# A change to a kernel

A Trainium2 kernel in Tile for eight cores. Each change is traced through the code before it is run; then its result is given, and at the end why.

## The inputs

From the reference program:

~~~python
D_MODEL = 2048
BATCH = 1
SEQ = 256
DEPTH = 2
N_A_LAYERS = DEPTH // 2
N_B_LAYERS = DEPTH - N_A_LAYERS
CONV_WIDTH = 31
CONV_DIM = D_MODEL
HEAD_DIM = 128
N_HEADS = D_MODEL // HEAD_DIM
ATTN_DIM = N_HEADS * HEAD_DIM
DILATED_GROUPS = ((128, 1), (512, 4), (2048, 16))
N_GROUPS = len(DILATED_GROUPS)
BLOCK = 128
N_BUCKETS = 32
MAX_EXACT = N_BUCKETS // 2
MAX_DISTANCE = 2048
EPS = 1e-6
kernel_name = "yoco_conformer_dilated_hybrid"
_drawn_inputs = setup_float32
def setup_float32(seed: int = 0) -> dict:
    key = jax.random.key(0)
    ks = jax.random.split(key, 16)
    f32 = jnp.float32
    D, E = D_MODEL, CONV_DIM
    nrm = lambda k, shape, scale: jax.random.normal(k, shape, f32) * scale
    return {
        "x": nrm(ks[0], (BATCH, SEQ, D), 1.0),
        "a_norm": 1.0 + nrm(ks[1], (N_A_LAYERS, D), 0.02),
        "a_w_in": nrm(ks[2], (N_A_LAYERS, D, 3 * E), D ** -0.5),
        "a_conv_w": nrm(ks[3], (N_A_LAYERS, CONV_WIDTH, E), CONV_WIDTH ** -0.5),
        "a_conv_b": nrm(ks[4], (N_A_LAYERS, E), 0.02),
        "a_ln_g": 1.0 + nrm(ks[5], (N_A_LAYERS, E), 0.02),
        "a_ln_b": nrm(ks[6], (N_A_LAYERS, E), 0.02),
        "a_w_out": nrm(ks[7], (N_A_LAYERS, E, D), E ** -0.5),
        "kv_norm": 1.0 + nrm(ks[8], (D,), 0.02),
        "w_kv": nrm(ks[9], (D, 2 * N_GROUPS * ATTN_DIM), D ** -0.5),
        "b_norm": 1.0 + nrm(ks[10], (N_B_LAYERS, D), 0.02),
        "b_w_in": nrm(ks[11], (N_B_LAYERS, D, (N_GROUPS + 1) * ATTN_DIM), D ** -0.5),
        "b_w_out": nrm(ks[12], (N_B_LAYERS, ATTN_DIM, D), ATTN_DIM ** -0.5),
        "rel_bias": nrm(ks[13], (N_BUCKETS, N_HEADS), 0.2),
        "final_norm": 1.0 + nrm(ks[14], (D,), 0.02),
    }
def setup_float32(seed=0):
    import zlib
    import numpy as np
    out = dict(_drawn_inputs(seed))
    spreads = {}
    factors = {'a_norm': 5.271,
     'a_conv_b': 3.67,
     'a_ln_g': 6.616,
     'a_ln_b': 7.917,
     'kv_norm': 8.0,
     'b_norm': 8.0,
     'rel_bias': 3.376,
     'final_norm': 2.785}
    for name, (base, spread) in spreads.items():
        noise = np.random.default_rng([zlib.crc32(name.encode()), seed]).standard_normal(out[name].shape)
        drawn = base * np.exp(spread * noise) if base else spread * noise
        out[name] = __import__('jax').numpy.asarray(drawn.astype(out[name].dtype))
    for name, factor in factors.items():
        out[name] = (out[name] * factor).astype(out[name].dtype)
    return out
def setup_inputs():
    return {k: jnp.asarray(v).astype(jnp.bfloat16) for k, v in setup_float32(0).items()}
~~~

## The kernel

This version passes the check below. Parts that the changes do not touch are left out, as marked.

~~~python
import math
import ml_dtypes
import numpy as np
from concourse import bass, mybir
BF = mybir.dt.bfloat16
HF = mybir.dt.float16
F32 = mybir.dt.float32
ACT = mybir.ActivationFunctionType
ALU = mybir.AluOpType
AX = mybir.AxisListType
ENG = mybir.EngineType
D = 2048
S = 256
KT = 16
TAPS = 31
PAD = TAPS - 1
EPS = 1e-6
HD = 128
NG = 3
NEG = -1.0e30
GROUP = [list(range(8))]
ALL = ("core_a", "core_b", "hbm")
def input_shard_spec():
    return {
# ... lines 25 to 32 left out
        "rel_bias": (None, ALL),
        "final_norm": (ALL,),
# ... lines 35 to 40 left out
def _tables():
    onehot = np.zeros((32, 384), np.float32)
    mask = np.zeros((2, NG, 384), np.float32)
# ... lines 44 to 49 left out
            mask[:, g, x] = 0.0 if ok else NEG
    return onehot, mask
def kernel(tc, ins, outs):
    nc = tc.nc
    onehot_np, mask_np = _tables()
    oh_d = nc.inline_tensor(onehot_np.astype(ml_dtypes.bfloat16), name="t5_onehot")
    mask_d = nc.inline_tensor(mask_np, name="dil_mask")
    jrev_d = nc.inline_tensor(np.ascontiguousarray(np.eye(128, dtype=np.float32)[::-1]).astype(ml_dtypes.bfloat16), name="jrev_c")
    with (
        tc.tile_pool(name="cst", bufs=1) as cst,
        tc.tile_pool(name="wts", bufs=8) as wts,
        tc.tile_pool(name="act", bufs=1) as sb,
        tc.tile_pool(name="tmp", bufs=2) as tmp,
        tc.tile_pool(name="drm", bufs=1, space=bass.MemoryType.DRAM) as drm,
        tc.tile_pool(name="ps", bufs=3, space=bass.MemoryType.PSUM) as ps,
        tc.tile_pool(name="psb", bufs=2, space=bass.MemoryType.PSUM) as psb,
        tc.tile_pool(name="pso", bufs=1, space=bass.MemoryType.PSUM) as pso,
    ):
        st_all = sb.tile([8, 2, 256], F32, name="st_all")
        y_all = sb.tile([128, 2, 8, 2, 128], HF, name="y_all")
        ss_all = sb.tile([8, 2, 128], F32, name="ss_all")
        xk_all = sb.tile([128, 2, 8, 2, 128], HF, name="xk_all")
        xb_all = sb.tile([128, 2, 8, 2, 128], HF, name="xb_all")
        o_all = y_all
        f_all = xk_all[:].rearrange("p h r c f -> p h r (c f)").bitcast(BF)
        fs_all = sb.tile([128, 2, 8, 1], F32, name="fs_all")
        with (
            tc.manual_schedule(engines={ENG.PE}),
            tc.collective(
                replica_groups=GROUP,
                shared_outs=[st_all[:], y_all[:], ss_all[:], xk_all[:], xb_all[:], fs_all[:]],
                sems=18,
            ) as cc,
        ):
            sems = list(cc.sems)
            def bcast(out_ap, in_ap, pattern):
                sem = sems.pop(0)
                inc = cc.remote_dma_broadcast_einops(out_ap, in_ap, remote_sem=sem, repeat=pattern)
                trig = cc.last_trigger
                cc.wait_inc(sem, inc, acquire=[out_ap])
                return trig
            def after(inst, dep):
                tc.add_manual_dep(
                    inst.ins,
                    dep.ins.name,
                    mybir.DependencyInfo(mybir.DependencyClass.Sync, mybir.DependencyReason.DATA),
                    reason="dma pacing",
                )
# ... lines 98 to 105 stand in the diff
            for ct in range(2):
                nc.scalar.dma_start(
                    out=rows[32 + 31 * ct:32 + 31 * ct + 31, :],
                    in_=ins["a_conv_w"][0, :, ct * 128:(ct + 1) * 128],
                )
            pid = nc.sync.partition_id()
            def wload(name, view, parts=2, dep=None):
                t = wts.tile([128, KT, 256], BF, tag="w", name=name)
                v = view.rearrange("(k p) e -> p k e", p=128)
                n = KT // parts
                for i in range(parts):
                    di = nc.sync.dma_start(out=t[:, i * n:(i + 1) * n, :], in_=v[:, i * n:(i + 1) * n, :])
                    if dep is not None:
                        after(di, dep)
                return t
            def colsl(w, part):
# ... lines 122 to 129 stand in the diff
            idf = cst.tile([128, 128], F32, name="idf")
            g.memset(idf[:], 1.0)
# ... lines 132 to 153 stand in the diff
            nc.vector.memset(epsb[:], EPS)
            mean_c = cst.tile([128, 1], BF, name="mean_c")
            nc.vector.memset(mean_c[:], 1.0 / D)
            mean_h = cst.tile([128, 1], HF, name="mean_h")
            nc.vector.memset(mean_h[:], 1.0 / D)
            ones8 = cst.tile([8, 128], F32, name="ones8")
            nc.vector.memset(ones8[:], 1.0)
            onesf = cst.tile([128, 128], F32, name="onesf")
            nc.vector.memset(onesf[:], 1.0)
            idh = cst.tile([128, 128], HF, name="idh")
            nc.vector.tensor_copy(idh[:], idf[:])
            idb = cst.tile([128, 128], BF, name="idb")
            nc.vector.tensor_copy(idb[:], idf[:])
            sc_bc = sb.tile([128, 2, 256], F32, name="sc_bc")
            sci_tok = sb.tile([128, 2], F32, name="sci_tok")
            pw = pso.tile([128, 512], F32, tag="po", name="pw")
            for i in range(9):
                nc.tensor.matmul(pw[:], wz_t[:, 0:128], wz_t[:], start=True, stop=True)
            def rstd_from(out, ms, tmp_tile):
                nc.scalar.activation(tmp_tile, ms, ACT.Ln, bias=epsb[:], scale=1.0)
                nc.scalar.activation(out, tmp_tile, ACT.Exp, scale=-0.5)
            def sigmoid(out, in_, w1, scale=-1.0):
                nc.scalar.activation(w1, in_, ACT.Exp, scale=scale)
# ... lines 177 to 186 stand in the diff
                    cs = slice(q * 512, (q + 1) * 512)
                    sq = tmp.tile([128, 512], BF, tag="sqj%d" % (q % 2), name="sq")
                    if q % 2 == 0:
                        nc.scalar.activation(
                            sq[:], xin[h][:, cs], ACT.Square, scale=D ** -0.5, accum_out=ssa[:, q:q + 1]
                        )
                    else:
                        nc.vector.scalar_tensor_tensor(
                            sq[:], xin[h][:, cs], 1.0 / D, xin[h][:, cs], ALU.mult, ALU.mult, accum_out=ssa[:, q:q + 1]
                        )
                ss = tmp.tile([128, 1], F32, tag="ss", name="ss")
# ... lines 198 to 280 stand in the diff
                    for i in range(TAPS):
                        nc.tensor.matmul(
                            p[:, ct, :],
                            dg[:, ct, i, :],
                            u[:, ct, h * 128 + i:h * 128 + i + 128],
                            start=(i == 0),
                            stop=(i == TAPS - 1),
                        )
                for ct in range(2):
                    nc.vector.tensor_scalar(c_sb[:, h, ct, :], p[:, ct, :], cb(ct), None, ALU.add)
                    nc.scalar.activation(csq[:, h, ct, :], p[:, ct, :], ACT.Square, bias=cb(ct))
            def stats(h):
                p = pso.tile([128, 512], F32, tag="po", name="pst")
                for ct in range(2):
                    nc.tensor.matmul(p[0:1, 0:128], mean_h[:], c_sb[:, h, ct, :], start=(ct == 0), stop=(ct == 1))
                for ct in range(2):
                    nc.tensor.matmul(p[0:1, 128:256], mean_c[:], csq[:, h, ct, :], start=(ct == 0), stop=(ct == 1))
                st = tmp.tile([1, 256], F32, tag="st", name="st")
                nc.vector.tensor_copy(st[:], p[0:1, 0:256])
                trig["e1%d" % h] = bcast(st_all[:, h, :], st[:], "R p f -> S (R p) f")
            def lnA(h):
                p = pso.tile([128, 2, 128], F32, tag="po", name="pl")
                nc.tensor.matmul(p[:].rearrange("p a b -> p (a b)"), ones8[:], st_all[:, h, :], start=True, stop=True)
# ... lines 304 to 325 stand in the diff
            bsrc = sb.tile([128, 2, 2, 128], HF, name="bsrc")
            def prep():
                for h in range(2):
                    dsc = tmp.tile([128, 2, 128], F32, tag="d", name="dsc")
                    for i in range(2):
                        nc.vector.tensor_scalar(dsc[:, i, :], idf[:], scs[h][:, i:i + 1], None, ALU.mult)
                    p = ps.tile([128, 512], F32, tag="pj", name="psc")
                    nc.tensor.matmul(p[:, 0:256], onesf[:], dsc[:].rearrange("p a b -> p (a b)"), start=True, stop=True)
                    nc.scalar.copy(sc_bc[:, h, :], p[:, 0:256])
                    pt = ps.tile([128, 4, 128], BF, tag="pj", name="pt")
# ... lines 336 to 361 stand in the diff
                        bsrc[:, h, ct, :], x1T[:, ct, hs], gb(ct), sc_bc[:, h, 0:128], ALU.mult, ALU.mult
                    )
                return sq
            def ssx(h, sq):
                p = pso.tile([128, 512], F32, tag="po", name="pss")
                for ct in range(2):
                    nc.tensor.matmul(p[0:1, 0:128], mean_c[:], sq[:, ct, :], start=(ct == 0), stop=(ct == 1))
                st = tmp.tile([1, 128], F32, tag="st3", name="st3")
                nc.vector.tensor_copy(st[:], p[0:1, 0:128])
                trig["e3s%d" % h] = bcast(ss_all[:, h, :], st[:], "R p f -> S (R p) f")
            rbc = sb.tile([128, S], F32, name="rbc")
            rtok = sb.tile([128, 2], F32, name="rtok")
            def rstdB(h):
                p = pso.tile([128, 512], F32, tag="po", name="pr")
                nc.tensor.matmul(p[:, 0:128], ones8[:], ss_all[:, h, :], start=True, stop=True)
                nc.tensor.matmul(p[:, 128:129], ss_all[:, h, :], ones8[:, 0:1], start=True, stop=True)
                l1 = tmp.tile([128, 129], F32, tag="l1", name="l1")
                rstd_from(l1[:], p[:, 0:129], l1[:])
                nc.vector.tensor_tensor(rtok[:, h:h + 1], l1[:, 128:129], sci_tok[:, h:h + 1], ALU.mult)
                nc.vector.tensor_tensor(rbc[:, h * 128:(h + 1) * 128], l1[:, 0:128], sc_bc[:, h, 128:256], ALU.mult)
            v_sb = sb.tile([128, 2, NG, 256], BF, name="v_sb")
            def mmV(gi, h):
                p = ps.tile([128, 512], F32, tag="pj", name="pV")
                for k in range(KT):
                    nc.tensor.matmul(
                        p[:, 0:256], xk_all[:, h, k // 2, k % 2, :], w_v[gi][:, k, :], start=(k == 0), stop=(k == KT - 1)
                    )
                return p
            def evV(gi, h, p):
                nc.scalar.mul(v_sb[:, h, gi, :], p[:, 0:256], rtok[:, h:h + 1])
            def projT(w, src, hd):
                p = ps.tile([128, 512], F32, tag="pj", name="pT")
                for k in range(KT):
                    nc.tensor.matmul(
                        p[:, 0:256],
                        w[:, k, hd * 128:(hd + 1) * 128],
                        src[:, :, k // 2, k % 2, :],
                        start=(k == 0),
# ... lines 400 to 462 stand in the diff
            szB = sb.tile([128, 2, S], F32, name="szB")
            y2 = sb.tile([128, 2, 2, 128], HF, name="y2")
            def projK(gi, hd):
                p = projT(w_k[gi], xk_all, hd)
                nc.vector.tensor_tensor(kT[:, hd, gi, :], p[:, 0:256], rbc[:], ALU.mult)
            def projQ(gi, hd):
                p = projT(w_q[gi], xb_all, hd)
                nc.vector.scalar_tensor_tensor(qT[:, hd, gi, :], p[:, 0:256], HD ** -0.5, rbc[:], ALU.mult, ALU.mult)
            def projZ(hd):
                p = projT(w_zb, xb_all, hd)
                zz = tmp.tile([128, S], F32, tag="zz", name="zz")
                nc.vector.tensor_tensor(zz[:], p[:, 0:256], rbc[:], ALU.mult)
                e = tmp.tile([128, S], F32, tag="ez", name="ez")
                sigmoid(e[:], zz[:], e[:])
                nc.vector.tensor_tensor(szB[:, hd, :], zz[:], e[:], ALU.mult)
            def att_s(hd, t):
                n = 128 * (t + 1)
                s = psb.tile([128, 1024], F32, tag="big", name="s")
                ts = slice(t * 128, (t + 1) * 128)
                banks = [[0, 1], [2]] if t == 1 else [[0, 1, 2]]
                for gs in banks:
                    lo, hi = gs[0], gs[-1] + 1
                    nc.tensor.matmul(s[:, lo * n:hi * n], jrev[:], brev[t][:, hd, lo:hi, :], start=True, stop=False)
                    for gi in gs:
                        nc.tensor.matmul(
                            s[:, gi * n:(gi + 1) * n], qT[:, hd, gi, ts], kT[:, hd, gi, 0:n], start=False, stop=(gi == gs[-1])
                        )
                sv = s[:, 0:NG * n]
                nm = tmp.tile([128, 1], F32, tag="nm", name="nm")
                nc.vector.reduce_max(nm[:], sv, axis=AX.X, negate=True)
                pe = tmp.tile([128, 768], BF, tag="pe", name="pe")
                den = tmp.tile([128, 1], F32, tag="den", name="den")
                nc.scalar.activation(pe[:, 0:NG * n], sv, ACT.Exp, bias=nm[:], accum_out=den[:])
                rd = tmp.tile([128, 1], F32, tag="rd", name="rd")
                nc.vector.reciprocal(rd[:], den[:])
                dr = tmp.tile([128, 128], BF, tag="dr", name="dr")
                nc.vector.tensor_scalar(dr[:], idb[:], rd[:], None, ALU.mult)
                return pe, dr
            def att_t(t, pe, dr):
                nblk = NG * (t + 1)
                ptp = psb.tile([128, 1024], F32, tag="big", name="ptp")
                for b in range(nblk):
                    nc.tensor.matmul(ptp[:, b * 128:(b + 1) * 128], pe[:, b * 128:(b + 1) * 128], dr[:], start=True, stop=True)
                pts = tmp.tile([128, 768], BF, tag="pts", name="pts")
                half = (nblk * 128) // 2
                nc.vector.tensor_copy(pts[:, 0:half], ptp[:, 0:half])
                nc.scalar.copy(pts[:, half:2 * half], ptp[:, half:2 * half])
                return pts
            def att_o(hd, t, pts, po):
                nb = t + 1
                for b in range(NG * nb):
                    gi, kb = b // nb, b % nb
                    nc.tensor.matmul(
                        po[:, t * 128:(t + 1) * 128],
                        v_sb[:, kb, gi, hd * 128:(hd + 1) * 128],
                        pts[:, b * 128:(b + 1) * 128],
                        start=(b == 0),
                        stop=(b == NG * nb - 1),
                    )
            def att_y(hd, t, po):
                ts = slice(t * 128, (t + 1) * 128)
                nc.vector.tensor_tensor(y2[:, t, hd, :], po[:, ts], szB[:, hd, ts], ALU.mult)
            def send_y(hd, t):
                bcast(o_all[:, t, :, hd, :], y2[:, t, hd, :], "R p f -> S p R f")
            x1r = sb.tile([128, 2, 256], F32, name="x1r")
            def x1tok(h):
                p = ps.tile([128, 512], F32, tag="pj", name="px")
# ... lines 530 to 536 stand in the diff
            for gi in range(NG):
                projQ(gi, 0)
            projK(0, 1)
            a00 = att_s(0, 0)
            a01 = att_s(0, 1)
            projK(1, 1)
            t00 = att_t(0, *a00)
            projK(2, 1)
            t01 = att_t(1, *a01)
            po = pso.tile([128, 512], F32, tag="po", name="po0")
            att_o(0, 0, t00, po)
            projQ(0, 1)
            att_o(0, 1, t01, po)
            projZ(0)
            for t in range(2):
                att_y(0, t, po)
                send_y(0, t)
            projQ(1, 1)
            projQ(2, 1)
            x1tok(0)
            x1tok(1)
            a10 = att_s(1, 0)
# ... lines 559 to 586 stand in the diff
                nc.scalar.activation(jk[:], x2[:, h, :], ACT.Square, scale=D ** -0.5, accum_out=fs[:, h, :])
                nc.vector.tensor_tensor(x2g[:, h, :], x2[:, h, :], gf[:], ALU.mult)
                bcast(fs_all[:, h], fs[:, h, :], "R p f -> S p R f")
                bcast(f_all[:, h], x2g[:, h, :], "R p f -> S p R f")
            o_d = outs[0].rearrange("o (t p) d -> p (o t) d", p=128)
            for h in range(2):
                sf = tmp.tile([128, 1], F32, tag="sf", name="sf")
                nc.vector.reduce_sum(sf[:], fs_all[:, h, :, 0], axis=AX.X)
                rstd_from(sf[:], sf[:], sf[:])
                ot = tmp.tile([128, 8, 256], BF, tag="xs", bufs=3, name="ot")
                nc.vector.tensor_scalar(ot[:], f_all[:, h], sf[:], None, ALU.mult)
                nc.sync.dma_start(out=o_d[:, h, :], in_=ot[:].rearrange("p r f -> p (r f)"))
~~~

## The check

Each version is built for the chip and then run in the instruction-level simulator with its race detector on. The run must end, and the outputs must be finite and agree with the reference within bounds. A version can fail by a data race, a semaphore race, a deadlock, NaN or inf, wrong values, a read of memory that it has not written, or a refusal by the build. The simulator fills memory that was never written with NaN and refuses most reads of bytes that still belong to an earlier tile. Tile gives a tile its slot at its first write; tiles of one tag take their slots in the order in which the code first writes them, while other ready work may be reordered; a deadlock over slots is found when the kernel is built. The race detector takes semaphore waits and drains, with what follows from them, as order. Queue order serves between TensorE's matmuls and transposes, except in the row-tile case below; on another engine it does not order a compute instruction's write after an earlier compute instruction's read, whatever the distance. It also counts as data races, when nothing orders them, two engines on one PSUM bank and 32-partition quadrant, reads included; two matmuls from different row tiles of one tiling mode into one bank and quadrant; and two Pool instructions in which different Q7 cores both read or both write the same 16 partitions, the cores being counted from each operand's start partition. A wait on an engine's compute instruction covers its earlier compute instructions. Most reads of SBUF or PSUM bytes last written under another tensor's name are refused, padding included.

## Change 1, to the kernel above

~~~diff
--- before.py
+++ after.py
@@ -98,8 +98,8 @@
             nc.scalar.preload_act_table_set("natural_log_exp_and_others")
             x_d = ins["x"].rearrange("o (t p) d -> p (o t) d", p=128)
             xin = [tmp.tile([128, D], BF, tag="xs", bufs=3, name="xin%d" % h) for h in range(2)]
-            for q in range(2):
-                nc.sync.dma_start(out=xin[0][:, q * 1024:(q + 1) * 1024], in_=x_d[:, 0, q * 1024:(q + 1) * 1024])
+            for q in range(4):
+                nc.sync.dma_start(out=xin[0][:, q * 512:(q + 1) * 512], in_=x_d[:, 0, q * 512:(q + 1) * 512])
             rows = cst.tile([128, 128], BF, name="rows")
             nc.vector.memset(rows[:], 0.0)
             nc.scalar.dma_start(out=rows[0:16, :], in_=ins["a_norm"][0, :].rearrange("(k p) -> k p", p=128))
@@ -122,8 +122,9 @@
                 return w[:, bass.ds(pid * 256 + part * D, 256)]
             a_w = ins["a_w_in"][0]
             w_b = wload("w_b", colsl(a_w, 1))
+            for q in range(2):
+                nc.sync.dma_start(out=xin[1][:, q * 1024:(q + 1) * 1024], in_=x_d[:, 1, q * 1024:(q + 1) * 1024])
             w_a = wload("w_a", colsl(a_w, 0))
-            nc.sync.dma_start(out=xin[1][:], in_=x_d[:, 1, :])
             w_z = wload("w_z", colsl(a_w, 2))
             w_oa = wload("w_oa", ins["a_w_out"][0])
             g = nc.gpsimd
@@ -132,22 +133,23 @@
             g.affine_select(
                 out=idf[:], in_=idf[:], compare_op=ALU.is_equal, fill=0.0, base=0, pattern=[[-1, 128]], channel_multiplier=1
             )
-            pidg = nc.gpsimd.partition_id()
+            rows_p = cst.tile([16, 128], BF, name="rows_p")
+            nc.vector.memset(rows_p[:], 0.0)
             for i, nm in enumerate(("a_conv_b", "a_ln_g", "a_ln_b", "kv_norm", "b_norm")):
                 v = ins[nm][0, :] if nm != "kv_norm" else ins[nm][:]
-                g.dma_start(out=rows[16 + 2 * i:18 + 2 * i, :], in_=v.rearrange("(k p) -> k p", p=128))
+                g.dma_start(out=rows_p[2 * i:2 + 2 * i, :], in_=v.rearrange("(k p) -> k p", p=128))
             xr = sb.tile([128, 2, 256], BF, name="xr")
-            g.dma_start(out=xr[:], in_=ins["x"][:, :, bass.ds(pidg * 256, 256)].rearrange("o (t p) d -> p (o t) d", p=128))
+            nc.sync.dma_start(out=xr[:], in_=ins["x"][:, :, bass.ds(pid * 256, 256)].rearrange("o (t p) d -> p (o t) d", p=128))
             oh = cst.tile([32, 384], BF, name="oh")
-            g.dma_start(out=oh[:], in_=oh_d[:, :])
+            nc.sync.dma_start(out=oh[:], in_=oh_d[:, :])
             rb = cst.tile([32, 2], BF, name="rb")
-            g.dma_start(out=rb[:], in_=ins["rel_bias"][:, :])
-            mk = cst.tile([2, NG, 384], F32, name="mk")
-            g.dma_start(out=mk[:], in_=mask_d[:, :, :])
+            nc.sync.dma_start(out=rb[:], in_=ins["rel_bias"][:, :])
+            mk = cst.tile([2 * NG, 384], F32, name="mk")
+            nc.sync.dma_start(out=mk[:], in_=mask_d.rearrange("a b f -> (a b) f"))
             gf = cst.tile([128, 256], BF, name="gf")
-            g.dma_start(out=gf[:], in_=ins["final_norm"][:].partition_broadcast(128))
+            nc.sync.dma_start(out=gf[:], in_=ins["final_norm"][:].partition_broadcast(128))
             jrev = cst.tile([128, 128], BF, name="jrev")
-            g.dma_start(out=jrev[:], in_=jrev_d[:, :])
+            nc.sync.dma_start(out=jrev[:], in_=jrev_d[:, :])
             wz_t = cst.tile([128, 512], BF, name="wz_t")
             nc.vector.memset(wz_t[:], 0.0)
             epsb = cst.tile([128, 1], F32, name="epsb")
@@ -177,10 +179,11 @@
                 nc.vector.tensor_scalar(w1, w1, 1e18, 1.0, ALU.min, ALU.add)
                 nc.scalar.activation(w1, w1, ACT.Ln)
                 nc.scalar.activation(out, w1, ACT.Exp, scale=-1.0)
-            prm_a = cst.tile([128, 16], F32, name="prm_a")
-            prm = cst.tile([128, 128], F32, name="prm")
+            prm_a = cst.tile([128, 96], F32, name="prm_a")
+            prm = cst.tile([128, 16], F32, name="prm")
             hT = sb.tile([128, 2, KT, 128], HF, tag="hT", name="hT")
             scs = []
+            rss = []
             def x_norm(h):
                 ssa = tmp.tile([128, 4], F32, tag="ssa", name="ssa")
                 for q in range(4):
@@ -198,83 +201,90 @@
                 nc.vector.reduce_sum(ss[:], ssa[:], axis=AX.X)
                 rs = tmp.tile([128, 1], F32, tag="rs", name="rs")
                 rstd_from(rs[:], ss[:], ss[:])
-                xs = tmp.tile([128, D], HF, tag="xs", bufs=3, name="xs")
-                for q in range(4):
-                    nc.vector.tensor_scalar(
-                        xs[:, q * 512:(q + 1) * 512], xin[h][:, q * 512:(q + 1) * 512], rs[:], None, ALU.mult
-                    )
+                dd = tmp.tile([128, 2, 128], BF, tag="dd", name="dd")
+                nc.vector.tensor_scalar(dd[:, 0, :], idf[:], rs[:], None, ALU.mult)
+                nc.vector.scalar_tensor_tensor(dd[:, 1, :], idf[:], rs[:], dd[:, 0, :], ALU.mult, ALU.subtract)
+                rss.append(rs)
+                return dd
+            def x_scale(h):
+                rs = rss[h]
                 sc = tmp.tile([128, 2], F32, tag="sc", name="sc")
                 nc.vector.tensor_scalar(sc[:, 0:1], rs[:], 1.0, None, ALU.min)
                 nc.vector.reciprocal(sc[:, 1:2], sc[:, 0:1])
                 nc.vector.tensor_copy(sci_tok[:, h:h + 1], sc[:, 1:2])
                 scs.append(sc)
-                return xs
-            def x_tr(h, xs):
+            def x_tr(h, dd):
                 for q in range(4):
-                    pt = ps.tile([128, 4, 128], HF, tag="pj", name="pt")
+                    pt = ps.tile([128, 4, 128], F32, tag="pj", name="pt")
                     for j in range(4):
                         k = q * 4 + j
-                        nc.tensor.transpose(pt[:, j, :], xs[:, k * 128:(k + 1) * 128], idh[:])
-                    if q % 2 == 1:
-                        for j in range(4):
-                            k = q * 4 + j
-                            nc.scalar.mul(hT[:, h, k, :], pt[:, j, :], prm_a[:, k:k + 1])
-                    else:
-                        nc.vector.tensor_tensor(
-                            hT[:, h, q * 4:q * 4 + 4, :],
-                            pt[:],
-                            prm_a[:, q * 4:q * 4 + 4].unsqueeze(2).to_broadcast([128, 4, 128]),
-                            ALU.mult,
-                        )
-            xs0 = x_norm(0)
+                        for i in range(2):
+                            nc.tensor.matmul(
+                                pt[:, j, :], xin[h][:, k * 128:(k + 1) * 128], dd[:, i, :], start=(i == 0), stop=(i == 1)
+                            )
+                    nc.vector.tensor_tensor(
+                        hT[:, h, q * 4:q * 4 + 3, :],
+                        pt[:, 0:3, :],
+                        prm_a[:, q * 4:q * 4 + 3].unsqueeze(2).to_broadcast([128, 3, 128]),
+                        ALU.mult,
+                    )
+                    nc.scalar.mul(hT[:, h, q * 4 + 3, :], pt[:, 3, :], prm_a[:, q * 4 + 3:q * 4 + 4])
+            dg = cst.tile([128, 2, TAPS, 128], BF, name="dg")
             pa = ps.tile([128, 512], BF, tag="pj", name="pa")
-            nc.tensor.transpose(pa[:, 0:16], rows[0:16, :], idb[0:16, 0:16])
-            nc.vector.tensor_copy(prm_a[:], pa[:, 0:16])
-            x_tr(0, xs0)
+            nc.tensor.transpose(pa[:, 0:96], rows[0:96, :], idb[0:96, 0:96])
+            nc.vector.tensor_copy(prm_a[:], pa[:, 0:96])
+            for ct in range(2):
+                g.affine_select(
+                    out=dg[:, ct],
+                    in_=prm_a[:, 32 + 31 * ct:63 + 31 * ct].unsqueeze(2).to_broadcast([128, TAPS, 128]),
+                    compare_op=ALU.is_equal,
+                    fill=0.0,
+                    base=0,
+                    pattern=[[0, TAPS], [-1, 128]],
+                    channel_multiplier=1,
+                )
+            x_tr(0, x_norm(0))
+            x_scale(0)
             u = sb.tile([128, 2, PAD + S], HF, name="u")
             nc.gpsimd.memset(u[:, :, 0:PAD], 0.0)
             szA = sb.tile([128, 2, S], F32, name="szA")
-            def projA(w, h):
+            def projA(w, h, mid=None):
                 p = ps.tile([128, 2, 128], F32, tag="pj", name="pA")
                 for ct in range(2):
                     for k in range(KT):
                         nc.tensor.matmul(
                             p[:, ct, :], w[:, k, ct * 128:(ct + 1) * 128], hT[:, h, k, :], start=(k == 0), stop=(k == KT - 1)
                         )
+                    if ct == 0 and mid is not None:
+                        mid()
                 return p
             def proj_b(h):
                 p = projA(w_b, h)
                 e = tmp.tile([128, 2, 128], F32, tag="eb", name="eb")
                 sigmoid(e[:], p[:], e[:])
                 return e
-            def proj_a(h, sg):
-                p = projA(w_a, h)
+            def proj_a(h, sg, mid=None):
+                p = projA(w_a, h, mid)
                 nc.vector.tensor_tensor(u[:, :, PAD + h * 128:PAD + (h + 1) * 128], p[:], sg[:], ALU.mult)
-            def proj_z(h):
-                p = projA(w_z, h)
+            def proj_z(h, mid=None):
+                p = projA(w_z, h, mid)
                 e = tmp.tile([128, 2, 128], F32, tag="eb", name="ez")
                 sigmoid(e[:], p[:], e[:])
                 nc.vector.tensor_tensor(szA[:, :, h * 128:(h + 1) * 128], p[:], e[:], ALU.mult)
             c_sb = sb.tile([128, 2, 2, 128], HF, name="c_sb")
             csq = sb.tile([128, 2, 2, 128], BF, name="csq")
             trig = {}
-            cb = lambda ct: prm[:, 16 + ct:17 + ct]
-            lg = lambda ct: prm[:, 18 + ct:19 + ct]
-            lb = lambda ct: prm[:, 20 + ct:21 + ct]
-            gk = lambda ct: prm[:, 22 + ct:23 + ct]
-            gb = lambda ct: prm[:, 24 + ct:25 + ct]
-            dg = cst.tile([128, 2, TAPS, 128], BF, name="dg")
+            cb = lambda ct: prm[:, 0 + ct:1 + ct]
+            lg = lambda ct: prm[:, 2 + ct:3 + ct]
+            lb = lambda ct: prm[:, 4 + ct:5 + ct]
+            gk = lambda ct: prm[:, 6 + ct:7 + ct]
+            gb = lambda ct: prm[:, 8 + ct:9 + ct]
+            nlb = lambda ct: prm[:, 10 + ct:11 + ct]
             def params():
                 pr = ps.tile([128, 512], BF, tag="pj", name="pr")
-                nc.tensor.transpose(pr[:, 0:128], rows[:], idb[:])
-                nc.vector.tensor_copy(prm[:], pr[:, 0:128])
-                for ct in range(2):
-                    for i in range(TAPS):
-                        wcol = prm[:, 32 + 31 * ct + i:33 + 31 * ct + i]
-                        if i % 2 == 0:
-                            nc.vector.tensor_scalar(dg[:, ct, i, :], idb[:], wcol, None, ALU.mult)
-                        else:
-                            nc.scalar.mul(dg[:, ct, i, :], idb[:], wcol)
+                nc.tensor.transpose(pr[:, 0:16], rows_p[:], idb[0:16, 0:16])
+                nc.vector.tensor_copy(prm[:], pr[:, 0:16])
+                nc.vector.tensor_scalar(prm[:, 10:12], prm[:, 4:6], -1.0, None, ALU.mult)
             def conv(h):
                 p = ps.tile([128, 2, 128], F32, tag="pj", name="pc")
                 for ct in range(2):
@@ -304,22 +314,28 @@
                 m2 = tmp.tile([128, 128], F32, tag="m2", name="m2")
                 nc.scalar.activation(m2[:], p[:, 0, :], ACT.Square)
                 d = tmp.tile([128, 2, 128], F32, tag="d", name="d")
-                nc.vector.tensor_tensor(
-                    d[:], c_sb[:, h, :, :], p[:, 0:1, :].to_broadcast([128, 2, 128]), ALU.subtract
-                )
                 va = tmp.tile([128, 128], F32, tag="va", name="va")
+                nc.vector.tensor_tensor(d[:, 0, :], c_sb[:, h, 0, :], p[:, 0, :], ALU.subtract)
                 nc.vector.tensor_tensor(va[:], p[:, 1, :], m2[:], ALU.subtract)
                 nc.vector.tensor_scalar(va[:], va[:], 0.0, None, ALU.max)
                 rstd_from(va[:], va[:], va[:])
-                nc.vector.tensor_tensor(d[:], d[:], va[:].unsqueeze(1).to_broadcast([128, 2, 128]), ALU.mult)
-                for ct in range(2):
-                    nc.vector.tensor_scalar(d[:, ct, :], d[:, ct, :], lg(ct), lb(ct), ALU.mult, ALU.add)
+                nc.vector.tensor_tensor(d[:, 1, :], c_sb[:, h, 1, :], p[:, 0, :], ALU.subtract)
                 e = tmp.tile([128, 2, 128], F32, tag="eb", name="ey")
-                sigmoid(e[:], d[:], e[:])
                 q = tmp.tile([128, 2, 128], F32, tag="q", name="q")
-                nc.vector.tensor_tensor(q[:], d[:], szA[:, :, h * 128:(h + 1) * 128], ALU.mult)
                 y = tmp.tile([128, 2, 128], HF, tag="y", name="y")
-                nc.vector.tensor_tensor(y[:], q[:], e[:], ALU.mult)
+                for ct in range(2):
+                    nc.vector.scalar_tensor_tensor(d[:, ct, :], d[:, ct, :], lg(ct), va[:], ALU.mult, ALU.mult)
+                    nc.scalar.activation(e[:, ct, :], d[:, ct, :], ACT.Exp, scale=-1.0, bias=nlb(ct))
+                for ct in range(2):
+                    nc.vector.tensor_scalar(e[:, ct, :], e[:, ct, :], 1e18, 1.0, ALU.min, ALU.add)
+                    nc.scalar.activation(e[:, ct, :], e[:, ct, :], ACT.Ln)
+                    nc.scalar.activation(e[:, ct, :], e[:, ct, :], ACT.Exp, scale=-1.0)
+                for ct in range(2):
+                    nc.vector.scalar_tensor_tensor(
+                        q[:, ct, :], d[:, ct, :], lb(ct), szA[:, ct, h * 128:(h + 1) * 128], ALU.add, ALU.mult
+                    )
+                for ct in range(2):
+                    nc.vector.tensor_tensor(y[:, ct, :], q[:, ct, :], e[:, ct, :], ALU.mult)
                 trig["e2%d" % h] = bcast(y_all[:, h], y[:], "R p c f -> S p R c f")
             x1T = sb.tile([128, 2, S], F32, name="x1T")
             xres = sb.tile([128, 2, S], F32, name="xres")
@@ -336,26 +352,27 @@
                     for ct in range(2):
                         nc.tensor.transpose(pt[:, ct, :], xr[:, h, ct * 128:(ct + 1) * 128], idb[:])
                     nc.vector.tensor_copy(xres[:, :, h * 128:(h + 1) * 128], pt[:, 0:2, :])
-            def outA(h):
+            def outA(h, mid=None):
                 hs = slice(h * 128, (h + 1) * 128)
                 ksrc = tmp.tile([128, 2, 128], HF, tag="ksrc", name="ksrc")
                 sq = tmp.tile([128, 2, 128], BF, tag="sqx", name="sqx")
-                p = ps.tile([128, 2, 128], F32, tag="pj", name="pO")
-                for ct in range(2):
+                for ct in range(2):
+                    p = ps.tile([128, 512], F32, tag="pj", name="pO")
                     for k in range(KT):
                         nc.tensor.matmul(
-                            p[:, ct, :],
+                            p[:, 0:128],
                             w_oa[:, k, ct * 128:(ct + 1) * 128],
                             y_all[:, h, k // 2, k % 2, :],
                             start=(k == 0),
                             stop=(k == KT - 1),
                         )
-                nc.vector.tensor_tensor(x1T[:, :, hs], p[:], xres[:, :, hs], ALU.add)
-                nc.scalar.activation(sq[:], x1T[:, :, hs], ACT.Square)
-                for ct in range(2):
+                    nc.vector.tensor_tensor(x1T[:, ct, hs], p[:, 0:128], xres[:, ct, hs], ALU.add)
                     nc.vector.scalar_tensor_tensor(
                         ksrc[:, ct, :], x1T[:, ct, hs], gk(ct), sc_bc[:, h, 0:128], ALU.mult, ALU.mult
                     )
+                    nc.scalar.activation(sq[:, ct, :], x1T[:, ct, hs], ACT.Square)
+                    if ct == 0 and mid is not None:
+                        mid()
                 trig["e3%d" % h] = bcast(xk_all[:, h], ksrc[:], "R p c f -> S p R c f")
                 for ct in range(2):
                     nc.vector.scalar_tensor_tensor(
@@ -400,63 +417,62 @@
                         stop=(k == KT - 1),
                     )
                 return p
-            sg0 = proj_b(0)
-            proj_a(0, sg0)
-            params()
-            xs1 = x_norm(1)
-            x_tr(1, xs1)
-            sg1 = proj_b(1)
-            conv(0)
-            proj_a(1, sg1)
-            stats(0)
-            prep()
-            proj_z(0)
-            lnA(0)
-            conv(1)
-            stats(1)
+            brev = []
+            def bias_tiles():
+                rb3 = cst.tile([32, 2, NG], BF, name="rb3")
+                nc.vector.tensor_copy(rb3[:], rb[:].unsqueeze(2).to_broadcast([32, 2, NG]))
+                pb = pso.tile([128, 512], F32, tag="po", name="pb")
+                nc.tensor.matmul(pb[0:2 * NG, 0:384], rb3[:].rearrange("p a b -> p (a b)"), oh[:], start=True, stop=True)
+                brow = cst.tile([2 * NG, 384], BF, name="brow")
+                nc.vector.tensor_tensor(brow[:], mk[:], pb[0:2 * NG, 0:384], ALU.add)
+                bd = drm.tile([2 * NG, 384], BF, name="bd")
+                g.dma_start(out=bd[:], in_=brow[:])
+                for t in range(2):
+                    n = 128 * (t + 1)
+                    bt = cst.tile([128, 2, NG, n], BF, name="brev%d" % t)
+                    src = bass.AP(bd[:].tensor, bd[:].offset + 128 * (1 - t), [[1, 128], [384, 6], [1, n]])
+                    g.dma_start(out=bt[:].rearrange("p a b f -> p (a b) f"), in_=src)
+                    brev.append(bt)
             w_kv = ins["w_kv"]
             b_w = ins["b_w_in"][0]
             w_v = [None] * NG
             w_k = [None] * NG
-            w_v[0] = wload("w_v0", colsl(w_kv, 1), dep=trig["e10"])
-            w_v[1] = wload("w_v1", colsl(w_kv, 3), dep=trig["e20"])
-            sq0 = outA(0)
-            proj_z(1)
+            w_v[0] = wload("w_v0", colsl(w_kv, 1))
+            sg0 = proj_b(0)
+            dd1 = x_norm(1)
+            proj_a(0, sg0)
+            x_tr(1, dd1)
+            x_scale(1)
+            sg1 = proj_b(1)
+            params()
+            conv(0)
+            proj_a(1, sg1, mid=lambda: stats(0))
+            w_v[1] = wload("w_v1", colsl(w_kv, 3), dep=trig["e10"])
+            bias_tiles()
+            prep()
+            proj_z(0, mid=lambda: lnA(0))
+            w_k[0] = wload("w_k0", colsl(w_kv, 0), dep=trig["e20"])
+            conv(1)
+            proj_z(1, mid=lambda: stats(1))
+            w_v[2] = wload("w_v2", colsl(w_kv, 5), dep=trig["e11"])
+            sq0 = outA(0, mid=lambda: lnA(1))
+            w_k[1] = wload("w_k1", colsl(w_kv, 2), dep=trig["e30"])
             ssx(0, sq0)
-            lnA(1)
-            w_v[2] = wload("w_v2", colsl(w_kv, 5), dep=trig["e30"])
-            w_k[0] = wload("w_k0", colsl(w_kv, 0), dep=trig["e21"])
+            w_k[2] = wload("w_k2", colsl(w_kv, 4), dep=trig["e21"])
             p = mmV(0, 0)
             rstdB(0)
             evV(0, 0, p)
+            evV(1, 0, mmV(1, 0))
             sq1 = outA(1)
-            evV(1, 0, mmV(1, 0))
+            p = mmV(2, 0)
             ssx(1, sq1)
-            evV(2, 0, mmV(2, 0))
-            rstdB(1)
+            evV(2, 0, p)
             for h in range(2):
                 trig["e3b%d" % h] = bcast(xb_all[:, h], bsrc[:, h], "R p c f -> S p R c f")
             dep = trig["e3b1"]
-            for gi in (1, 2):
-                w_k[gi] = wload("w_k%d" % gi, colsl(w_kv, 2 * gi), dep=dep)
             w_q = [wload("w_q%d" % gi, colsl(b_w, gi), dep=dep) for gi in range(NG)]
             w_zb = wload("w_zb", colsl(b_w, NG), dep=dep)
             w_ob = wload("w_ob", ins["b_w_out"][0], dep=dep)
-            pb = pso.tile([128, 512], F32, tag="po", name="pb")
-            nc.tensor.matmul(pb[0:2, 0:384], rb[:], oh[:], start=True, stop=True)
-            brow = cst.tile([2, NG, 384], BF, name="brow")
-            nc.vector.tensor_tensor(
-                brow[:], mk[:], pb[0:2, 0:384].unsqueeze(1).to_broadcast([2, NG, 384]), ALU.add
-            )
-            bd = drm.tile([2 * NG, 384], BF, name="bd")
-            nc.scalar.dma_start(out=bd[:].rearrange("(a b) f -> a b f", a=2), in_=brow[:])
-            brev = []
-            for t in range(2):
-                n = 128 * (t + 1)
-                bt = cst.tile([128, 2, NG, n], BF, name="brev%d" % t)
-                src = bass.AP(bd[:].tensor, bd[:].offset + 128 * (1 - t), [[1, 128], [384, 6], [1, n]])
-                nc.scalar.dma_start(out=bt[:].rearrange("p a b f -> p (a b) f"), in_=src)
-                brev.append(bt)
             kqT = sb.tile([128, 2, 2, NG, S], HF, tag="hT", name="kqT")
             kT = kqT[:, 0]
             qT = kqT[:, 1]
@@ -530,7 +546,10 @@
                 for ct in range(2):
                     nc.tensor.transpose(p[:, ct * 128:(ct + 1) * 128], x1T[:, ct, h * 128:(h + 1) * 128], idf[:])
                 nc.scalar.copy(x1r[:, h, :], p[:, 0:256])
-            for gi in range(NG):
+            p = mmV(0, 1)
+            rstdB(1)
+            evV(0, 1, p)
+            for gi in (1, 2):
                 evV(gi, 1, mmV(gi, 1))
             for gi in range(NG):
                 projK(gi, 0)
@@ -559,28 +578,31 @@
             a11 = att_s(1, 1)
             projZ(1)
             t10 = att_t(0, *a10)
-            po = pso.tile([128, 512], F32, tag="po", name="po1")
-            t11 = att_t(1, *a11)
-            att_o(1, 0, t10, po)
-            att_y(1, 0, po)
-            send_y(1, 0)
-            att_o(1, 1, t11, po)
-            att_y(1, 1, po)
-            send_y(1, 1)
             x2 = sb.tile([128, 2, 256], F32, name="x2")
             x2g = sb.tile([128, 2, 256], BF, name="x2g")
             fs = sb.tile([128, 2, 1], F32, name="fs")
             pf = [ps.tile([128, 512], F32, tag="pj", name="pF%d" % h) for h in range(2)]
-            for hd in range(2):
-                for h in range(2):
-                    for r in range(8):
-                        nc.tensor.matmul(
-                            pf[h][:, 0:256],
-                            o_all[:, h, r, hd, :],
-                            w_ob[:, 2 * r + hd, :],
-                            start=(hd == 0 and r == 0),
-                            stop=(hd == 1 and r == 7),
-                        )
+            def outB(h, hd):
+                for r in range(8):
+                    nc.tensor.matmul(
+                        pf[h][:, 0:256],
+                        o_all[:, h, r, hd, :],
+                        w_ob[:, 2 * r + hd, :],
+                        start=(hd == 0 and r == 0),
+                        stop=(hd == 1 and r == 7),
+                    )
+            outB(0, 0)
+            po = pso.tile([128, 512], F32, tag="po", name="po1")
+            att_o(1, 0, t10, po)
+            att_y(1, 0, po)
+            send_y(1, 0)
+            t11 = att_t(1, *a11)
+            outB(1, 0)
+            att_o(1, 1, t11, po)
+            att_y(1, 1, po)
+            send_y(1, 1)
+            outB(0, 1)
+            outB(1, 1)
             for h in range(2):
                 nc.vector.tensor_tensor(x2[:, h, :], pf[h][:, 0:256], x1r[:, h, :], ALU.add)
                 jk = tmp.tile([128, 256], BF, tag="jk", name="jk")
~~~

### Trace

1. Hunks in the diff's order.
- `xin[0]` loads as four DMAs of 512 columns. `xin[1]` loads as two, between `w_b` and `w_a`.
- The small parameters move to a new `rows_p[16,128]`. `xr`, `oh`, `rb`, `mk`, `gf` and `jrev` load on the sync queue, and `mk` becomes [6,384].
- `prm_a` becomes [128,96] and `prm` becomes [128,16].
- `x_norm` returns `dd`, a bf16 high/low diagonal. `x_tr` multiplies by it into an F32 `pt` (tag "pj"). `x_scale` is split off.
- `dg` is built by two `affine_select` calls on Pool.
- `projA`, `proj_a`, `proj_z` and `outA` gain `mid` callbacks. The indices of `cb`..`gb` change and `nlb` is new.
- `lnA` is rewritten with per-`ct` operations.
- `outA` takes one "pj" bank per `ct`.
- The main sequence is reordered: bias tiles are made earlier, and the weight loads have new deps.
- `mmV(0,1)` and `rstdB(1)` move. The output product is split into `outB(h, hd)`, with `att_t(1, *a11)` placed later.

2. Loads. For q = 0, 1, 2, 3 the slices are 0:512 through 1536:2048, which cover 2048 columns. `xin[1]` takes 0:1024 and 1024:2048. Tag "xs" has 3 slots and now serves xin0, xin1 and the two `ot` tiles, each 4096 bytes per partition. The second `ot` needs a slot of an xin tile, whose last reader is `x_tr`. The space is enough.

3. `rows_p`: i = 0 writes rows 0:2 and i = 4 writes rows 8:10. Rows 10:16 keep the memset zeros. The transpose `pr[:, 0:16], rows_p[:], idb[0:16, 0:16]` gives columns 0..9 as conv_b, ln_g, ln_b, kv_norm and b_norm. `cb` at 0, `lg` at 2, `lb` at 4, `gk` at 6 and `gb` at 8 agree. `prm[:, 10:12]` is then overwritten with minus columns 4:6, which is `nlb`. All 16 columns are written before they are read.

4. `prm_a`: rows 0:16 hold a_norm, 32:63 and 63:94 hold the taps, and the rest is memset zero. The transpose of rows 0:96 starts at partition 0 and has an even count of bf16 outputs, so the pairing warning on bf16 transposes does not bite. `dg` reads columns 32:63 and 63:94. The pattern value is p - j, kept where it is zero, so tap i becomes a diagonal. Pool reads and writes SBUF only, all on 128 partitions from 0, so each core stays on its own 16 partitions.

5. `x_tr`: does `start=(i == 0)` for j = 1 destroy group j = 0? The Trainium skill's page "PSUM — Partial Sum Buffer" says that `first_mm` clears written-bits over the bank, not the data. Group j = 0 has had both its matmuls by then, and the same holds for j = 3. The product is x.T times diag(rs), with `dd[:,1]` holding the residue of the bf16 rounding. ScalarE and VectorE both read `pt`'s bank; Tile serialises same-bank pairs of one tile. The values hold.

6. Bias: `rb3[32,2,3]` flattened gives column a*3+b carrying head a. `pb[0:6, 0:384]` uses 1536 bytes of one bank. The rows of `mk` are (a b), in the same order. For t = 0 the last element read in a row is 128+127+127 = 382, and for t = 1 it is 0+127+255 = 382. Both lie inside 384. The Pool DMAs that write and then read `bd` are ordered through the tile `bd`.

7. Semaphores: two broadcasts each for e1, e2, e3, e3s and e3b make 10, plus 4 from `send_y` and 4 at the end, so 18 = `sems=18`. Each `dep=trig[...]` must exist when read. "e10" comes from `stats(0)` inside `proj_a(1, ...)`, "e20" from `lnA(0)` inside `proj_z(0, ...)`, "e11" from `stats(1)`, and "e21" from `lnA(1)` inside `outA(0, ...)`. Each is set before the wload that names it.

8. `mid` ordering. `projA` calls `mid()` after the `ct == 0` matmuls and before `return p`. For `proj_a(1, sg1, mid=lambda: stats(0))`, `stats(0)` reads `c_sb` and `csq` of h = 0, which `conv(0)` wrote one statement earlier. The group open in "pj" is in another bank from "po". This case is sound.

9. `proj_z(0, mid=lambda: lnA(0))`: what does `lnA(0)` read? It reads `st_all[:, 0, :]` (broadcast by `stats(0)`), `c_sb[:, 0]`, `prm` and, in the new lines, `q[:, ct, :], d[:, ct, :], lb(ct), szA[:, ct, h * 128:(h + 1) * 128], ALU.add, ALU.mult`. With h = 0 that is `szA[:, 0, 0:128]` and `szA[:, 1, 0:128]`. Who writes them? The only printed writer is in `proj_z`: `nc.vector.tensor_tensor(szA[:, :, h * 128:(h + 1) * 128], p[:], e[:], ALU.mult)`. It stands after `p = projA(w_z, h, mid)`. The traced order is:
- matmuls ct = 0 of z
- all of `lnA(0)`, with its read of `szA` columns 0:128
- matmuls ct = 1
- the sigmoid
- the write of `szA` columns 0:128.

10. Could an earlier statement have filled `szA`? Before this point the sequence is `proj_b(0)`, `x_norm(1)`, `proj_a(0)`, `x_tr(1)`, `x_scale(1)`, `proj_b(1)`, `params`, `conv(0)`, `proj_a(1)`, `bias_tiles` and `prep`. None names `szA`, and the tile has no memset. Could the scheduler move the write ahead? The two touch the same bytes, and the read comes first in the trace, so the edge makes the write wait for the read. In the old order `proj_z(0)` had returned before `lnA(0)`, so the read had data.

11. Is the same true for h = 1? `proj_z(1, mid=lambda: stats(1))` returns before `outA(0, mid=lambda: lnA(1))`, so `szA` columns 128:256 are written first. Only h = 0 is hit.

12. The rest of `lnA`: d = (c - mean)·lg·va, then exp(-d - lb) through `nlb`, then (d + lb)·szA·e. The algebra matches the old form. With unwritten `szA`, NaN would enter `q`, `y` and the broadcast `y_all`.

13. Weights: eight tiles fill the slots through `w_v2`. `w_k1` and `w_k2` take those of `w_b` and `w_a`, which are finished by then. `w_q2` needs `w_v0`, whose last reader `mmV(0, 1)` waits for nothing from the later loads. No cycle shows.

14. `outB`: `pf` takes two of the three "pj" slots after `projZ(1)`. Per h the flags are start at (0, 0) and stop at (1, 7), in separate banks. `outB(0,0)` needs the y of hd = 0, which was sent earlier. `po1` is allocated after `po0` has been read. This closes.

15. Weighing. One fault is certain on every schedule: VectorE's read of `szA[:, ct, 0:128]` in `lnA(0)` precedes its only write. It is met at the read itself, before NaN can reach an output. A builder's complaint about a tile read before its first write is less likely. The forecast is a read of memory that was never written.

Verdict before the run: it reads memory that it has not written, or goes out of bounds (chance of passing: 3 in 100).

### Result

The version read memory that it had not written, or went out of bounds.

~~~text
concourse.bass_interp.WorkerFailure: Worker process crashed during simulation: 1 (exit code 1), 2 (exit code 1), 3 (exit code 1), 4 (exit code 1), 5 (exit code 1), 6 (exit code 1), 7 (exit code 1), 8 (exit code 1)
Worker 1 raised RuntimeError: Attempt to read data for sbuf tensor szA_282 (id: 51) accessed memory that's uninitialized
(The other workers' errors are in this exception's `raised`, and on stderr.)
~~~

## Trying a fix

Step 9 found this fault. The message's `szA_282`, named by worker 1, is the tile `szA`, read by `lnA(0)` from `mid` inside `proj_z(0)`. A repair must let `proj_z(0)` write columns 0:128 first; calling `lnA(0)` right after it does so. The other `mid` calls read written tiles.

~~~diff
--- before.py
+++ after.py
@@ -451,5 +451,6 @@
             bias_tiles()
             prep()
-            proj_z(0, mid=lambda: lnA(0))
+            proj_z(0)
+            lnA(0)
             w_k[0] = wload("w_k0", colsl(w_kv, 0), dep=trig["e20"])
             conv(1)
~~~

The write of `szA[:, :, 0:128]` now stands before its read, so Tile makes the read wait for it. `trig["e20"]` is still set before `w_k0` names it, and the broadcast count stays 18. Tag "eb" with two slots now sees `ez` before `ey`, as in the passing kernel. No new tile or slot is added. What remains is a fault in the many reordered parts that the early crash hid, such as numerics. Chance of passing: 87 in 100.

The patched version passed the check.

The run confirms that moving `lnA(0)` behind `proj_z(0)` removes the refused read; the patched version was not run on a chip. The patch cures the fault. It gives up one line of the change: the `lnA` matmul and statistics of h = 0 placed between the two halves of `proj_z(0)`. Keeping the callback and moving only the product with `szA`, and what follows it, behind `proj_z(0)` would order the same bytes; that version was not run.

## Why change 1 failed

The deciding rule, that a VectorE read of SBUF never written fails, comes from the message and the check. Before the change, `lnA(0)` was called after `proj_z(0)` had returned, and that order protected the read.

A chip would be harmed too (not run): the code multiplies by whatever bytes lay there, and the gate for the first 128 tokens never enters `y_all`.

The trace in hindsight. The forecast was right, and by the real cause. Steps 9, 10 and 11 decided it, and they hold: the order of read and write, the absence of an earlier writer, and the limit to h = 0. Recounted: 10 + 4 + 4 broadcasts equal `sems=18`, the last bias index is 382 for both values of t, and eight weight tiles are loaded through `w_v2`. Step 8's remark on an open group is loose: when `mid()` runs, the `ct == 0` group has had its `stop` and the `ct == 1` group has not begun, so no group is open in that "pj" tile; its conclusion holds. The result settles step 15's doubt whether the builder would object first: the workers crashed during simulation. The bias and `outB` conclusions are borne out only by the patched version, which keeps those lines and passes the check as a whole.

To carry over. When a callback is inserted inside a helper that returns to its caller, list every tile the callback reads and check that the bytes it reads are written before the place of the callback, not only in the rest of the helper or in the caller after the helper returns; do this for each call and half.
